# A change to a kernel

A Trainium2 kernel in Tile. Each change is traced through the code before it is run; then its result is given, and at the end why.

## The inputs

From the reference program:

~~~python
D_MODEL = 1024
BATCH = 1
SEQ = 256
DEPTH = 2
GRID_W = 64
CTX_LEN = 256
HEAD_DIM = 64
MIX_W = D_MODEL
Q_BLOCK = 128
ROPE_THETA = 10000.0
DIFF_HEADS = MIX_W // 2 // (2 * HEAD_DIM)
DIFF_QK = DIFF_HEADS * 2 * HEAD_DIM
DIFF_V = DIFF_HEADS * 2 * HEAD_DIM
GQA_HEADS = MIX_W // 2 // HEAD_DIM
GQA_KV_HEADS = max(1, GQA_HEADS // 4)
GQA_GROUP = GQA_HEADS // GQA_KV_HEADS
GQA_Q = GQA_HEADS * HEAD_DIM
GQA_KV_W = GQA_KV_HEADS * HEAD_DIM
AB_Q = DIFF_QK + GQA_Q
AB_KV = DIFF_QK + DIFF_V + 2 * GQA_KV_W
AB_OUT = DIFF_V + GQA_Q
WINDOW = 128
WIN_HEADS = MIX_W // 2 // HEAD_DIM
WIN_KV_HEADS = max(1, WIN_HEADS // 4)
WIN_GROUP = WIN_HEADS // WIN_KV_HEADS
WIN_Q = WIN_HEADS * HEAD_DIM
WIN_KV_W = WIN_KV_HEADS * HEAD_DIM
NA_HEADS = MIX_W // 2 // HEAD_DIM
NA_W = NA_HEADS * HEAD_DIM
NA_ROWS_MAX = 8
NA_COLS = 16
CD_Q = WIN_Q + NA_W
CD_KV = 2 * WIN_KV_W + 2 * NA_W
CD_OUT = WIN_Q + NA_W
N_GROUPS = 4
EXPERTS_PER_GROUP = 8
TOP_K_IN_GROUP = 2
MOE_BLOCK = 128
def setup_inputs(seed=0):
    out = dict(first_inputs(seed))
    for name, value in second_inputs(seed + 1).items():
        if name != "x":
            out[name + "_2"] = value
    return out
def setup_inputs(seed=0):
    import zlib
    import numpy as np
    out = dict(_drawn_inputs(seed))
    spreads = {}
    factors = {'mod_b': 5.454,
     'diff_lambda': 7.594,
     'diff_subln_g': 52.28,
     'gqa_qk_g': 63.425,
     'cd_w_out': 4.265,
     'win_sink': 40.815,
     'na_rpb': 51.881,
     'moe_b_group': 64.0,
     'moe_b_router': 54.472,
     'attn_sinks_2': 8.0}
    for name, (base, spread) in spreads.items():
        noise = np.random.default_rng([zlib.crc32(name.encode()), seed]).standard_normal(out[name].shape)
        drawn = base * np.exp(spread * noise) if base else spread * noise
        out[name] = jnp.asarray(drawn.astype(out[name].dtype))
    for name, factor in factors.items():
        out[name] = (out[name] * factor).astype(out[name].dtype)
    return out
~~~

## The kernel

This version passes the check below. Parts that the changes do not touch are left out, as marked.

~~~python
import math
from contextlib import ExitStack, contextmanager
import numpy as np
import concourse.bass as bass
import concourse.tile as tile
from concourse import mybir
F32 = mybir.dt.float32
F32R = mybir.dt.float32r
I32 = mybir.dt.int32
AF = mybir.ActivationFunctionType
ALU = mybir.AluOpType
AX = mybir.AxisListType
ENG = mybir.EngineType
PSUM = bass.MemoryType.PSUM
DRAM = bass.MemoryType.DRAM
P = 128
D = 1024
KT = 8
ALPHA = 4.0 ** 0.25
LN_EPS = 1e-5
RMS_EPS = 1e-6
# ... lines 22 to 27 stand in the diff
HEAD_PAIRS = [0, 4, 1, 5, 2, 6, 3, 7]
def _dense_layout():
    lay, n = {}, 0
    for name, count, half in (
        ("ab_in", 5, True), ("ab_out", 2, False), ("cd_in", 5, True), ("cd_out", 2, False),
        *((f"{s}{l}", c, h) for l in range(2) for s, c, h in (
            ("proj", 14, True), ("br_a", 1, False), ("br_b", 1, False), ("br_c", 1, False),
            ("out", 2, False), ("ffn", 11, False), ("down", 6, True))),
    ):
        lay[name] = (n, count, half)
        n += count
    return lay, n
DENSE, N_DENSE = _dense_layout()
C_IDENT, C_TRI, C_ONES, C_IOTA, C_ROPE, C_PIDX = 0, 128, 256, 384, 512, 768
C_PART, C_IOTAM = C_PIDX + 1, C_PIDX + 3
N_CONST = C_IOTAM + 2 * P
def _constants():
    c = np.zeros((P, N_CONST), np.float32)
    p = np.arange(P)
    c[:, C_IDENT:C_IDENT + P] = np.eye(P)
    c[:, C_TRI:C_TRI + P] = p[:, None] < p[None, :]
# ... lines 49 to 59 left out
    for tt in range(2):
# ... lines 61 to 68 left out
    m[0, :, 0:256] = np.where(dist >= 0, dist, BIG)
    m[0, :, 256:512] = np.where((dist >= 0) & (dist < 128), dist, BIG)
    for tt in range(2):
        dq = (tt * P + p)[:, None] - np.arange(256)[None, :]
        m[1, :, tt * 256:tt * 256 + 256] = np.where(np.abs(dq) <= 128, 0.0, -BIG)
# ... lines 74 to 78 left out
class Builder:
    def __init__(self, ctx, tc, io, stop=None):
        self.tc, self.nc, self.io, self.stop = tc, tc.nc, io, stop
        nc = self.nc
        pool = lambda **k: ctx.enter_context(tc.tile_pool(**k))
        self.cpool = pool(name="const", bufs=1)
# ... lines 85 to 91 left out
    def constants(self):
        nc = self.nc
        c = self.cpool.tile([P, N_CONST], F32, name="cst")
        nc.scalar.dma_start(c, self.io["cst"])
        self.cst = c
        self.ident = c[:, C_IDENT:C_IDENT + P]
        self.tri = c[:, C_TRI:C_TRI + P]
        self.ones = c[:, C_ONES:C_ONES + P]
        self.iota = c[:, C_IOTA:C_IOTA + P]
        self.pidx = c[:, C_PIDX:C_PIDX + 1]
        self.brow = self.cpool.tile([P, N_BROW], F32, name="brow")
        nc.scalar.dma_start(self.brow, self.io["brow"].partition_broadcast(P))
        self.lncols = self.cpool.tile([P, 16, KT], F32, name="lncols")
        nc.scalar.dma_start(self.lncols, self.io["lncols"])
        self.mhalf = self.cpool.tile([P, 16], F32, name="mhalf")
        nc.vector.memset(self.mhalf, -0.5)
    def wpiece(self, src):
        pool = self.wpool
        if self.wextra is not None and self.wcount % (WRING + self.wextra[1]) >= WRING:
# ... lines 111 to 115 left out
    def dense(self, name, i, hs):
# ... lines 117 to 119 left out
        for a in range(1 if half and i == count - 1 else 2):
            w = self.wpiece(self.io["wd"][n0 + i][:, 2048 * a:2048 * a + 2048])
            for b in range(2):
# ... lines 123 to 127 left out
                parts.append((h, lo))
# ... lines 129 to 148 left out
    def bankB(self):
        return self.bank(self.side if self.lane else "B")
# ... lines 151 to 163 left out
    def to_hilo(self, src, n, xh, xl, k0, tok, scale=None, cols=None, pool=None):
# ... lines 165 to 167 left out
        for g in range(0, n, 4):
            m = min(4, n - g)
            b = self.bankB().rearrange("p (k t) -> p k t", k=4)
            for k in range(m):
                nc.tensor.transpose(b[:, k], src[g + k], self.ident)
            h = xh[:, k0 + g:k0 + g + m, tok:tok + P]
            lo = xl[:, k0 + g:k0 + g + m, tok:tok + P]
            if cols is not None:
# ... lines 176 to 183 left out
            if scale is None:
# ... lines 185 to 190 left out
    def silu_c(self, pool):
        nc = self.nc
        cc = pool.tile([P, KT * 32], F32, name="cc")
        nc.scalar.dma_start(cc, self.io["cc"])
        th = pool.tile([P, KT * 32], F32, name="cth")
        nc.scalar.activation(th, cc, AF.Tanh, scale=0.5)
        sc = self.cpool.tile([P, KT, 32], F32, name="sc")
# ... lines 198 to 207 left out
    def mods(self, l, g, pool, ev):
# ... lines 209 to 211 left out
        nc.scalar.dma_start(mb, self.io["modb"][l, g])
        for i in range(4):
            if i:
                yield
            for kk in range(2):
                k = 2 * i + kk
                w = self.wpiece(self.io["wmod"][l, g, i][:, kk * 2048:kk * 2048 + 2048])
# ... lines 219 to 223 left out
        if g == 0:
            b = self.bankB().rearrange("p (c s) -> p c s", c=4)
            for c in range(4):
                nc.tensor.transpose(b[:, c], row[:, c * P:c * P + P], self.ident)
            v = b.rearrange("p c (j r) -> p j c r", j=4)
            for r in range(2):
                sc = self.cpool.tile([P, KT], F32, name=f"scol{l}{r}")
                sh = self.cpool.tile([P, KT], F32, name=f"hcol{l}{r}")
# ... lines 232 to 238 left out
                self.cols[l].append((sc, sh))
        elif g == 1:
            self.sh2 = self.cpool.tile([64, 512], F32, tag="sh2", name="sh2")
# ... lines 242 to 244 left out
        else:
            nc.vector.tensor_scalar(row[0:64], row[0:64], 1.0, None, ALU.add)
            gb = []
            for i in range(2):
                t = ev.tile([P, 512], F32, tag="ev", name="gb")[0:64]
                nc.scalar.dma_start(t, self.io["lnp"][l, i])
                nc.vector.tensor_tensor(t, row[0:64], t, ALU.mult)
                gb.append(t)
# ... lines 253 to 277 left out
    def rope(self, src, dst, tt, heads, pool):
# ... lines 279 to 281 left out
        cos = self.cst[:, o:o + 64].unsqueeze(1).to_broadcast([P, heads, 64])
# ... lines 283 to 286 left out
        for half in range(2):
            sn = self.cst[:, o + 64 + 32 * half:o + 96 + 32 * half].unsqueeze(1).to_broadcast([P, heads, 32])
# ... lines 289 to 291 left out
    def rms_heads(self, src, dst, heads, grow, pool):
# ... lines 293 to 298 left out
        nc.vector.tensor_reduce(ss, sq, AX.X, ALU.add)
        r = self.rsqrt(ss, 1.0 / 64, RMS_EPS, heads)
        d3 = dst.rearrange("p (h d) -> p h d", d=64)
        nc.vector.tensor_tensor(d3, s3, r.unsqueeze(2).to_broadcast([P, heads, 64]), ALU.mult)
        nc.vector.tensor_tensor(d3, d3, grow.unsqueeze(1).to_broadcast([P, heads, 64]), ALU.mult)
    def transpose_out(self, src, n, dst, scale=None):
        nc = self.nc
        b = self.bankB().rearrange("p (k t) -> p k t", k=4)
        for k in range(n):
            nc.tensor.transpose(b[:, k], src[:, k * P:k * P + P], self.ident)
        if scale is None:
# ... lines 310 to 312 left out
    def scores(self, q, k, n):
        s = []
        for i in range(2):
# ... lines 316 to 318 left out
            s.append(b)
        return s
    def softmax_pair(self, s, n, pool, sink=None):
        nc = self.nc
        mx = self.sm(2)
        for i in range(2):
            nc.vector.reduce_max(mx[:, i:i + 1], s[i][:, :n], axis=AX.X)
        if sink is not None:
# ... lines 327 to 331 left out
        for i in range(2):
            p = pool.tile([P, 512], F32, tag="p", name="p")
            nc.scalar.activation(p[:, :n], s[i][:, :n], AF.Exp, bias=nm[:, i:i + 1], accum_out=ss[:, i:i + 1])
            ps.append(p)
        if sink is not None:
# ... lines 337 to 344 left out
    def pt(self, p, n, pool, eng=0):
        nc = self.nc
        b = self.bankB().rearrange("p (k t) -> p k t", k=4)
        m = n // P
        for k in range(m):
            nc.tensor.transpose(b[:, k], p[:, k * P:k * P + P], self.ident)
# ... lines 351 to 356 left out
    def pipeline(self, units):
        last = None
        for front, back in units:
            r = front()
            if last:
                last()
            last = lambda back=back, r=r: back(*r)
        last()
# ... lines 365 to 367 left out
    def heads_out(self, out, ob, rs):
        self.nc.vector.tensor_tensor(
            out.rearrange("p c (h d) -> p c h d", h=2), ob.rearrange("p (c h d) -> p c h d", c=4, h=2),
            rs.rearrange("p (c h) -> p c h", c=4).unsqueeze(3).to_broadcast([P, 4, 2, 64]), ALU.mult)
    def project(self, sl, xh, xl, tts, cols, evac, tick=False):
        for tt in tts:
# ... lines 374 to 381 left out
    def lam(self, pool):
# ... lines 383 to 386 left out
        s = self.cpool.tile([P, 2], F32, name="lams")
        nc.vector.tensor_reduce(s, pr, AX.X, ALU.add)
        e = self.cpool.tile([P, 2], F32, name="lame")
        nc.scalar.activation(e, s, AF.Exp)
        nl = self.cpool.tile([P, 1], F32, name="nlam")
# ... lines 392 to 394 left out
        sg = self.cpool.tile([P, P], F32, name="sublng")
        nc.vector.tensor_scalar(sg, self.brow[:, B_SUBLN:B_SUBLN + P], 1.0 - _lambda_init(0), None, ALU.mult)
        self.sublng = sg
    def layer0_attention(self, ctx):
        tc, nc, io = self.tc, self.nc, self.io
# ... lines 400 to 404 left out
        with tc.tile_pool(name="xin", bufs=1) as xp:
# ... lines 406 to 409 left out
            for _ in range(4):
# ... lines 411 to 413 left out
            for tt in range(4):
                if tt == 1:
                    w0 = self.dense("ab_in", 0, hp)
                with tc.issue_after(self.wlast):
                    nc.sync.dma_start(xin[tt], io["x" if tt < 2 else "ctx"][(tt % 2) * P:(tt % 2) * P + P])
                self.to_hilo(xin[tt], KT, xh, xl, 0, tt * P, cols=self.cols[0][tt // 2], pool=ev)
        with ExitStack() as c2:
# ... lines 421 to 447 left out
            def kvg_evac(tt, acc):
# ... lines 449 to 455 left out
                self.transpose_out(t, 1, kg[:, tt * P:tt * P + P].unsqueeze(1))
            def keys(tt):
                return (0, 512) if tt < 2 else (256, 256)
            def diff(tt):
# ... lines 460 to 467 left out
                def back(h, ps, ss):
                    if h == 0:
                        st["ob"] = self.bankB()
# ... lines 471 to 482 left out
                    nc.vector.tensor_tensor(o3, b3, rs.unsqueeze(2).to_broadcast([P, 4, P]), ALU.mult)
# ... lines 484 to 486 left out
                    nc.vector.tensor_reduce(sv, sq, AX.X, ALU.add)
                    r = self.rsqrt(sv, 1.0 / P, RMS_EPS, 4)
                    nc.vector.tensor_tensor(o3, o3, r.unsqueeze(2).to_broadcast([P, 4, P]), ALU.mult)
                    nc.vector.tensor_tensor(o3, o3, self.sublng.unsqueeze(1).to_broadcast([P, 4, P]), ALU.mult)
                return [(lambda h=h: front(h), lambda *r, h=h: back(h, *r)) for h in range(4)]
            def gqa(tt):
# ... lines 493 to 497 left out
                def back(i, ps, ss):
                    if i == 0:
                        st["ob"], st["rs"] = self.bankB(), self.sm(8)
# ... lines 501 to 528 left out
    def out_and_norm(self, l, name, hp, xh, xl, ev, tts, ctx, route):
        tc, nc, io = self.tc, self.nc, self.io
# ... lines 531 to 534 left out
        def residual(i):
            def f(tt, acc):
                t = ev.tile([P, 512], F32, tag="ev", name="t")
                c = slice(i * 512, i * 512 + 512)
                hs = self.h(tt)[:, c]
                nc.vector.tensor_tensor(t, acc, rows[tt // 2][0][:, c], ALU.mult)
                nc.vector.scalar_tensor_tensor(hs, hs, ALPHA, t, ALU.mult, ALU.add)
                if i == 1:
                    finish(tt)
            return f
        def finish(tt):
            h = self.h(tt)
            self.normalize(h)
            f = tp.tile([P, D], F32, tag="f", name="f")
            nc.vector.tensor_tensor(f, h, rows[tt // 2][1], ALU.mult)
            nc.vector.tensor_tensor(f, f, rows[tt // 2][2], ALU.add)
            nc.gpsimd.dma_start(self.fbuf[tt * P:tt * P + P], f)
            route(tt, f)
        for i in range(2):
            self.project(self.dense(name, i, hp), xh, xl, tts, 512, residual(i))
    def gather(self, src, tab, c, dst):
# ... lines 556 to 561 stand in the diff
        fbuf, logits = self.fbuf, self.logits
        ybuf = self.dram.tile([2 * T, D], F32, name=f"ybuf{l}")
        def mt(shape, name, dt=F32):
# ... lines 565 to 570 stand in the diff
            nc.gpsimd.memset(xg, 0.0)
        L = logits
        g = L[:, :, 0:4]
        gmax = mt([P, nt], "gmax")
        nc.vector.tensor_reduce(gmax, g, AX.X, ALU.max)
        sub = mt([P, nt, 4], "gsub")
        gb = gmax.unsqueeze(2).to_broadcast([P, nt, 4])
        nc.vector.tensor_tensor(sub, g, gb, ALU.subtract)
        nc.scalar.activation(sub, sub, AF.Exp)
        gs = mt([P, nt], "gs")
        nc.vector.tensor_reduce(gs, sub, AX.X, ALU.add)
# ... lines 582 to 599 stand in the diff
            nc.vector.tensor_tensor(sel[:, t].rearrange("p e g -> p g e"),
                                    L[:, t, 4:36].rearrange("p (g e) -> p g e", g=4),
                                    ohg[:, t].unsqueeze(2).to_broadcast([P, 4, 8]), ALU.mult)
        ein = mt([P, nt, 8], "ein")
        nc.vector.tensor_reduce(ein, sel, AX.X, ALU.add)
        oh1, v1 = first_hot(ein, 8, "f1")
        ein2 = mt([P, nt, 8], "ein2")
        nc.vector.scalar_tensor_tensor(ein2, oh1, -BIG, ein, ALU.mult, ALU.add)
        oh2, v2 = first_hot(ein2, 8, "f2")
        E = [mt([P, nt, NE], f"E{a}") for a in range(2)]
        for a, oh in enumerate((oh1, oh2)):
            for t in range(nt):
                nc.vector.tensor_tensor(E[a][:, t].rearrange("p (g e) -> p g e", g=4),
                                        ohg[:, t].unsqueeze(2).to_broadcast([P, 4, 8]),
                                        oh[:, t].unsqueeze(1).to_broadcast([P, 4, 8]), ALU.mult)
        EE = mt([P, nt, NE], "EE")
        nc.vector.tensor_tensor(EE, E[0], E[1], ALU.add)
        EC = mt([P, nt, NE], "EC")
# ... lines 618 to 653 stand in the diff
        nc.tensor.matmul(mb[0:NE, 0:NE], lhsT=eix, rhs=uh, start=True, stop=True)
        mb2 = self.bankB()
        nc.tensor.matmul(mb2[0:NE, 0:NE], lhsT=cnt, rhs=uh, start=True, stop=True)
        meta = keep([1, 2 * NE], "meta", I32)
        nc.vector.tensor_copy(meta[:, 0:NE], mb[0:1, 0:NE])
        nc.vector.tensor_copy(meta[:, NE:2 * NE], mb2[0:1, 0:NE])
        ubase = mt([P, NE], "ubase")
        nc.vector.tensor_scalar(ubase, urow, float(T), None, ALU.mult)
        rank = self.bankB()[:, 0:nt * NE].rearrange("p (t e) -> p t e", t=nt)
        nc.tensor.matmul(rank, lhsT=self.tri, rhs=EE, start=True, stop=False)
        nc.tensor.matmul(rank, lhsT=self.ones, rhs=EC, start=False, stop=True)
        pos = mt([P, 2, nt], "pos")
        pm = mt([P, nt, NE], "pm")
        nc.vector.tensor_tensor(pm, rank, ubase.unsqueeze(1).to_broadcast([P, nt, NE]), ALU.add)
        tmp = mt([P, nt, NE], "ptmp")
        for a in range(2):
            nc.vector.tensor_tensor(tmp, E[a], pm, ALU.mult)
            nc.vector.tensor_reduce(pos[:, a], tmp, AX.X, ALU.add)
        posi = mt([P, 2, nt], "posi", I32)
        nc.vector.tensor_copy(posi, pos)
        phi, plo = [], []
        for name, c, op, out in (("hi", 7, ALU.logical_shift_right, phi), ("lo", 127, ALU.bitwise_and, plo)):
            i = mt([P, 2, nt], f"{name}i", I32)
            nc.vector.tensor_scalar(i, posi, c, None, op)
            f = mt([P, 2, nt], f"{name}f")
            nc.vector.tensor_copy(f, i)
            out.append(f)
        phi, plo = phi[0], plo[0]
        def rows_of(src):
            x = mt([P, GC], "sx")
            nc.vector.tensor_scalar(x, src, 0.0, float(1 << 16), ALU.is_equal, ALU.mult)
            nc.vector.tensor_tensor(x, x, src, ALU.add)
            return x
        GC = NE * nt
        tb, sb, qb = (self.bankB()[:, 0:GC] for _ in range(3))
        obs = {}
        for out, parts in ((tb, self.iota[:, 0:P]), (sb, self.cst[:, C_IOTAM:C_IOTAM + P]),
                           (qb, self.cst[:, C_IOTAM + P:C_IOTAM + 2 * P])):
            for t in range(nt):
                for a in range(2):
                    if out is tb:
                        tok = self.sm(1)
                        nc.vector.tensor_scalar(tok, self.pidx, float(a * T + t * P + 1), None, ALU.add)
                        obs[t, a] = mt([P, GC], f"ob{t}{a}_", F32R)
                        nc.vector.tensor_scalar(obs[t, a], self.iota[:, 0:GC], phi[:, a, t:t + 1], tok,
                                                ALU.is_equal, ALU.mult)
                    oa = rp.tile([P, P], F32R, tag="oa", name="oa", bufs=2)
                    nc.vector.tensor_scalar(oa, parts, plo[:, a, t:t + 1], None, ALU.is_equal)
                    nc.tensor.matmul(out, lhsT=oa, rhs=obs[t, a],
                                     start=t == 0 and a == 0, stop=t == nt - 1 and a == 1)
            if out is tb:
                tx = rows_of(tb)
                gx = mt([P, GC], "gx")
                nc.vector.tensor_scalar(gx, tb, float(T), float(T), ALU.is_gt, ALU.mult)
                gtab = keep([P, GC], "gtab", I32)
                nc.vector.scalar_tensor_tensor(gtab, tx, -1.0, gx, ALU.add, ALU.subtract)
                meta2 = keep([1, 2 * NE], "meta2", I32)
                nc.vector.scalar_tensor_tensor(meta2, gtab[0:1, 0:2 * NE], 0.0, meta, ALU.mult, ALU.add)
        def gather(c, xg):
            return self.gather(fbuf, gtab, c, xg)
        for u in range(AHEAD):
            self.gathered = gather(u * nt, XG[u]).ins
        stabs = [keep([P, GC], "stab", I32)]
        nc.vector.tensor_scalar(stabs[0], tx, -1.0, None, ALU.add)
        for i, b in enumerate((sb, qb)):
            sx = rows_of(b)
            nc.vector.tensor_scalar(sx, sx, -1.0, float(2 << i), ALU.add, ALU.mult)
            stabs.append(keep([P, GC], f"stab{i}", I32))
            nc.vector.tensor_scalar(stabs[-1], sx, self.cst[:, C_PART + i:C_PART + i + 1], None, ALU.add)
        e2 = mt([P, nt], "e2")
        nc.vector.tensor_tensor(e2, v2, v1, ALU.subtract)
        nc.scalar.activation(e2, e2, AF.Exp)
        den = mt([P, nt], "den")
# ... lines 727 to 731 left out
        return meta, meta2, gtab, stabs, rw, XG, ybuf
    def expert_weights(self, src):
        return [[self.wpiece(src(i, slice(2048 * a, 2048 * a + 2048))) for a in range(2)] for i in range(3)]
    def experts(self, l, nt, mp, first, meta, meta2, gtab, stabs, XG, ybuf):
        tc, nc = self.tc, self.nc
        T = nt * P
        AHEAD = len(XG)
        wm = self.io["wmoe"][l]
        def gather(c, xg):
            self.gather(self.fbuf, gtab, c, xg)
        def rows_T(xg, xT):
            for i in range(2):
                xb = self.bankB().rearrange("p (k t) -> p k t", k=4)
                for k in range(4):
                    nc.tensor.transpose(xb[:, k], xg[:, (4 * i + k) * P:(4 * i + k + 1) * P], self.ident)
                nc.vector.tensor_copy(xT[:, 4 * i:4 * i + 4], xb)
        def scatter(parts, c, ys):
            nc.gpsimd.indirect_dma_start(
                out=ybuf.rearrange("r (m d) -> (r m) d", m=1 << parts),
                out_offset=bass.IndirectOffsetOnAxis(ap=stabs[parts][:, c:c + 1], axis=0), in_=ys, in_offset=None,
                bounds_check=(2 * T << parts) - 1, oob_is_err=False)
        def w2slice(W, k, a, n):
            return W[2][k // 2][:, k % 2 * D + a:k % 2 * D + a + n]
        def wslice(W, m, k, f):
            return W[m][k // 4][:, k % 4 * 512 + f * 256:k % 4 * 512 + f * 256 + 256]
        def quarter(c, W, xT, between):
            hb = self.bankB()[:, 0:128].rearrange("p (k t) -> p k t", k=2)
            hT = mp.tile([P, 4, P], F32, tag="hT", name="hT", bufs=2)[:, 0:2, 0:64]
            acc = self.bankA()[:, 0:256]
            for k in range(KT):
                for m in range(2):
                    for f in range(2):
                        r = 64 * m + 32 * f
                        nc.tensor.matmul(acc[r:r + 32], lhsT=xT[:, k, 0:32], rhs=wslice(W, m, k, f),
# ... lines 766 to 770 left out
            for i in range(2):
                nc.tensor.transpose(hb[:, i], s[:, i * P:i * P + P], self.ident[0:64, 0:64])
            nc.vector.tensor_copy(hT, hb)
            yb = self.bankA()[:, 0:256]
            for k in range(4):
                for m in range(4):
                    nc.tensor.matmul(yb[32 * m:32 * m + 32], lhsT=hT[:, k % 2, 32 * (k // 2):32 * (k // 2) + 32],
                                     rhs=w2slice(W, k, 256 * m, 256), start=k == 0, stop=k == 3)
# ... lines 779 to 781 left out
        def half(c, W, xT, between):
            hb = self.bankB()[:, 0:256].rearrange("p (k t) -> p k t", k=4)
            hT = mp.tile([P, 4, P], F32, tag="hT", name="hT", bufs=2)
            for f in range(2):
                acc = self.bankA()[:, 0:256]
                for k in range(KT):
                    for m in range(2):
                        nc.tensor.matmul(acc[64 * m:64 * m + 64], lhsT=xT[:, k, 0:64], rhs=wslice(W, m, k, f),
# ... lines 790 to 795 left out
                for i in range(2):
                    nc.tensor.transpose(hb[:, 2 * f + i], s[:, i * P:i * P + P], self.ident[0:64, 0:64])
                nc.vector.tensor_copy(hT[:, 2 * f:2 * f + 2, 0:64], hb[:, 2 * f:2 * f + 2])
            yb = self.bankA()
            for k in range(4):
                for m in range(2):
                    nc.tensor.matmul(yb[64 * m:64 * m + 64], lhsT=hT[:, k, 0:64],
                                     rhs=w2slice(W, k, m * 512, 512), start=k == 0, stop=k == 3)
# ... lines 804 to 806 left out
        def full(c, W, xT, between):
            hb = self.bankB().rearrange("p (k t) -> p k t", k=4)
            hT = mp.tile([P, 4, P], F32, tag="hT", name="hT", bufs=2)
            for f in range(2):
                acc = [self.bankA()[:, 0:256] for _ in range(2)]
                for m in range(2):
                    for k in range(KT):
                        nc.tensor.matmul(acc[m], lhsT=xT[:, k], rhs=wslice(W, m, k, f),
                                         start=k == 0, stop=k == KT - 1)
                s = mp.tile([P, 256], F32, tag="s", name="s", bufs=2)
                nc.scalar.activation(s, acc[0], AF.Silu)
                nc.vector.tensor_tensor(s, s, acc[1], ALU.mult)
                if f == 0:
                    between()
                for i in range(2):
                    nc.tensor.transpose(hb[:, 2 * f + i], s[:, i * P:i * P + P], self.ident)
                nc.vector.tensor_copy(hT[:, 2 * f:2 * f + 2], hb[:, 2 * f:2 * f + 2])
            yb = [self.bankA() for _ in range(2)]
            for k in range(4):
                for m in range(2):
                    nc.tensor.matmul(yb[m], lhsT=hT[:, k], rhs=w2slice(W, k, m * 512, 512),
                                     start=k == 0, stop=k == 3)
            ys = mp.tile([P, D], F32, tag="y0", name="ys", bufs=2)
# ... lines 830 to 839 stand in the diff
            nc.gpsimd.memset(xe, 0.0)
# ... lines 841 to 850 stand in the diff
            if not last:
                with tc.If(after > P):
                    gather((u + 1) * nt + 1, XE[(u + 1) % 2])
            def between():
                if not last:
                    rows_T(XG[(u + 1) % AHEAD], XT[(u + 1) % 2])
            def group(g, xT):
                b = (lambda: None) if g else between
                c = u * nt + g
                with tc.If(n > P * g + 32) as more:
                    with tc.If(n > P * g + 64) as big:
                        full(c, W, xT, b)
                        if g + 1 < nt:
                            with tc.If(n > P * (g + 1)):
                                if g:
                                    gather(c + 1, XE[u % 2])
                                rows_T(XE[u % 2], XT[2])
                                group(g + 1, XT[2])
                    with big.Else():
                        half(c, W, xT, b)
                with more.Else():
                    quarter(c, W, xT, b)
            group(0, XT[u % 2])
            if not last:
                with tc.If(after > 0):
                    unit(u + 1, after)
        n0 = load(meta, NE, T)
        with tc.If(n0 > P):
            gather(1, XE[0])
        unit(0, n0)
    def combine(self, l, ybuf, rw, gates, nt, ctx):
        tc, nc, io = self.tc, self.nc, self.io
        tp = ctx.enter_context(tc.tile_pool(name=f"ct{l}", bufs=2))
        for tt in range(nt):
            y = []
            for a in range(2):
                t = tp.tile([P, D], F32, tag=f"y{a}", name="y")
                r0 = (a * nt + tt) * P
                nc.sync.dma_start(t, ybuf[r0:r0 + P])
                y.append(t)
            h = self.h(tt)
            nc.scalar.activation(y[0], y[0], AF.Copy, scale=rw[:, 0, tt:tt + 1])
            nc.vector.scalar_tensor_tensor(y[0], y[1], rw[:, 1, tt:tt + 1], y[0], ALU.mult, ALU.add)
            nc.vector.tensor_tensor(y[0], y[0], gates[tt // 2], ALU.mult)
            nc.vector.scalar_tensor_tensor(h, h, ALPHA, y[0], ALU.mult, ALU.add)
            self.normalize(h)
    def layer1_attention(self, ctx, after_inputs):
        tc, nc, io = self.tc, self.nc, self.io
# ... lines 899 to 903 left out
        for tt in range(4):
            self.to_hilo(self.h(tt), KT, xh, xl, 0, tt * P, cols=self.cols[1][tt // 2], pool=ev)
        after_inputs()
        with ExitStack() as c2:
# ... lines 908 to 915 left out
            nc.scalar.dma_start(wins, io["masks"][1])
# ... lines 917 to 928 left out
            def kvw_evac(tt, acc):
# ... lines 930 to 935 left out
                self.transpose_out(t, 1, kw[:, tt * P:tt * P + P].unsqueeze(1))
            def attend(kind, tt):
# ... lines 938 to 940 left out
                def front(i):
                    sc = self.scores(qs[:, i], kn[:, i] if kind else kw, 512)
                    for j in range(2):
                        bias = win
                        if kind:
                            bias = pp.tile([P, 256], F32, tag="nb", name="nb", bufs=4)
                            nc.gpsimd.dma_start(bias, io["nabias"][tt, 2 * i + j])
# ... lines 948 to 950 left out
                def back(i, ps, ss):
                    if i == 0:
                        st["ob"], st["rs"] = self.bankB(), self.sm(8)
# ... lines 954 to 957 left out
                        nc.vector.reciprocal(rs[:, hd:hd + 1], ss[:, j:j + 1])
                        t = self.pt(ps[j], 512, pp, j)
                        self.av(ob[:, hd * 64:hd * 64 + 64], t, [V[:, k, c:c + 64] for k in range(4)])
                    if i == 3:
                        self.heads_out(qs, ob, rs)
                        if not kind:
                            self.to_hilo([qs[:, k] for k in range(4)], 4, xh, xl, 0, tt * P)
                return [(lambda i=i: front(i), lambda *r, i=i: back(i, *r)) for i in range(4)]
            self.project(self.dense("cd_in", 0, hp), xh, xl, range(2), 512, t_evac(qn, 0.125))
            self.project(self.dense("cd_in", 1, hp), xh, xl, range(4), 512, t_evac(kn, None))
            self.project(self.dense("cd_in", 2, hp), xh, xl, range(4), 512, v_evac)
            self.pipeline(attend(1, 0) + attend(1, 1))
            with self.filling():
                self.project(self.dense("cd_in", 3, hp), xh, xl, range(2), 512, qw_evac)
            with self.filling():
                self.project(self.dense("cd_in", 4, hp), xh, xl, range(4), 256, kvw_evac)
            for tt in range(2):
                self.to_hilo([qn[:, k, tt * P:tt * P + P] for k in range(4)], 4, xh, xl, 4, tt * P)
            self.pipeline(attend(0, 0) + attend(0, 1))
        return hp, xh, xl, ev
    def router(self, l, nt, pool):
# ... lines 979 to 985 stand in the diff
            fT = pool.tile([P, KT, P], F32, tag="fT", name="fT")
            for g in range(2):
                b = self.bankB().rearrange("p (k t) -> p k t", k=4)
                for k in range(4):
                    nc.tensor.transpose(b[:, k], f[:, (4 * g + k) * P:(4 * g + k + 1) * P], self.ident)
                nc.scalar.activation(fT[:, 4 * g:4 * g + 4], b, AF.Copy)
            lb = self.bankB()
# ... lines 993 to 998 stand in the diff
            self.to_hilo(self.hlat[:, tt], KT, xh, xl, 0, tt * P,
                         cols=(self.lncols[:, i], self.lncols[:, i + 1]), pool=ev)
    def residual_rows(self, i, pool):
        rows = [self.bcast(self.io["rows"][i + j:i + j + 1], pool, name=f"ln{j}") for j in range(2)]
        for tt in range(2):
            self.gain_bias(self.hlat[:, tt], *rows, self.nc.gpsimd)
    def block2(self, l):
        tc, nc, io = self.tc, self.nc, self.io
        with ExitStack() as ctx:
            pool = lambda **k: ctx.enter_context(tc.tile_pool(**k))
            hp = pool(name=f"hi2{l}", bufs=6)
            xp = pool(name=f"xT2{l}", bufs=1)
            ev = pool(name=f"ev2{l}", bufs=5)
            def xT():
                return [xp.tile([P, KT, 256], F32R, tag=f"x{a}", name=f"x2{a}") for a in "hl"]
            xh, xl = xT()
            with ExitStack() as c1:
                self.banks(c1, **BANKS2)
                self.lane = 1
                self.take(6 + 4 * l, xh, xl, ev)
                self.mixer2(l, c1, hp, xh, xl, ev, xT)
# ... lines 1020 to 1022 left out
    def mixer2(self, l, ctx, hp, xh, xl, ev, xT):
        tc, nc, io = self.tc, self.nc, self.io
# ... lines 1025 to 1028 left out
        nc.scalar.dma_start(cw, io["convw"][l])
        with ExitStack() as c1:
# ... lines 1031 to 1040 left out
            nc.scalar.dma_start(dists, io["masks"][0])
# ... lines 1042 to 1048 left out
            def kva_evac(tt, acc):
# ... lines 1050 to 1052 left out
                self.transpose_out(t, 1, ak[:, tt * P:tt * P + P].unsqueeze(1))
# ... lines 1054 to 1068 left out
            def attend(kind, tt):
# ... lines 1070 to 1082 left out
                def back(i, ps, ss):
                    if i == 0:
                        st["ob"], st["rs"] = self.bankB(), self.sm(8)
# ... lines 1086 to 1110 left out
        mp = ctx.enter_context(tc.tile_pool(name=f"mg{l}", bufs=1))
# ... lines 1112 to 1136 left out
        for tt in range(2):
# ... lines 1138 to 1148 left out
    def ffn2(self, l, ctx, hp, ev, xT):
        tc, nc, io = self.tc, self.nc, self.io
# ... lines 1151 to 1156 left out
        if l == 1:
            rows = [self.bcast(io["rows"][14 + i:15 + i], fp, name=f"fln{i}") for i in range(2)]
# ... lines 1159 to 1167 left out
        acc = [[self.bankA() for _ in range(2)] for _ in range(2)]
        for i in range(6):
            nk = 4 if i < 5 else 2
            sl = self.dense(f"down{l}", i, hp)
            for tt in range(2):
                s = slice(tt * P, tt * P + P)
                for half in range(2):
                    for kk in range(nk):
                        k = 4 * i + kk
                        wh, wl = sl(kk * D + half * 512, 512)
                        self.mm3(acc[tt][half], gh[:, k, s], gl[:, k, s], wh, wl, k == 0, k == 21)
        for tt in range(2):
            h = self.hlat[:, tt]
            for half in range(2):
                hs = h[:, half * 512:half * 512 + 512]
                nc.vector.scalar_tensor_tensor(hs, hs, ALPHA, acc[tt][half], ALU.mult, ALU.add)
            self.normalize(h)
            if l == 1:
                self.gain_bias(h, *rows, nc.vector)
                nc.scalar.dma_start(io["out"][tt * P:tt * P + P], h)
    def moe_scope(self, l, nt):
# ... lines 1189 to 1195 stand in the diff
            nx = 7 if l == 0 else 9
# ... lines 1197 to 1202 stand in the diff
                meta, meta2, gtab, stabs, rw, XG, ybuf = self.route_tokens(l, nt, mp, rp)
                rows = [self.bcast(self.io["rows"][4 * l + i:4 * l + i + 1], gp, f"ln{i}", bp) for i in range(2)]
                gates = [self.bcast(self.mrow[l][r:r + 1, 3], gp, f"gate{r}", bp) for r in range(nt // 2)]
                with tc.issue_after(self.gathered):
                    for tt in range(nt):
# ... lines 1208 to 1214 stand in the diff
    def h(self, tt):
        return self.hlat[:, tt] if tt < 2 else self.hctx[:, tt - 2]
    def build(self):
        tc, nc, io = self.tc, self.nc, self.io
        def right(name):
            cm = tc.tile_pool(name=name, bufs=1, side="right")
            return cm, cm.__enter__().tile([P, 2, D], F32, name=name)
        with ExitStack() as ctx:
            self.banks(ctx, **BANKS0)
            hp, xh, xl, ev = self.layer0_attention(ctx)
            cm_lat, self.hlat = right("hlat")
            cm_ctx, self.hctx = right("hctx")
            for tt in range(4):
                nc.scalar.dma_start(self.h(tt), io["x" if tt < 2 else "ctx"][(tt % 2) * P:(tt % 2) * P + P])
            rp = ctx.enter_context(tc.tile_pool(name="rt0", bufs=1))
            self.out_and_norm(0, "ab_out", hp, xh, xl, ev, range(4), ctx, self.router(0, 4, rp))
        self.moe_scope(0, 4)
        with ExitStack() as ctx:
            self.banks(ctx, **BANKS1)
            hp, xh, xl, ev = self.layer1_attention(ctx, lambda: cm_ctx.__exit__(None, None, None))
            rp = ctx.enter_context(tc.tile_pool(name="rt1", bufs=1))
# ... lines 1236 to 1243 left out
def tile_kernel(tc, io, **k):
    with ExitStack() as ctx:
        Builder(ctx, tc, io, **k).build()
def _pack(w, cols):
    k, n = w.shape
    return [np.ascontiguousarray(w[:, a:a + cols].reshape(k // P, P, -1).transpose(1, 0, 2)).reshape(P, -1)
            for a in range(0, n, cols)]
def _pack_rows(w, kt):
    k, n = w.shape
    return [np.ascontiguousarray(w[a:a + kt * P].reshape(-1, P, n).transpose(1, 0, 2)).reshape(P, -1)
            for a in range(0, k, kt * P)]
def pack_inputs(inputs):
# ... lines 1256 to 1259 left out
    def put(name, tiles):
        n0, count, _ = DENSE[name]
        assert len(tiles) == count, (name, len(tiles))
        for i, t in enumerate(tiles):
            wd[n0 + i, :, :t.shape[1]] = t
# ... lines 1265 to 1300 left out
    wmoe = np.empty((2, NE, 3, P, 4096), f32)
    wmoe[:, :, 0] = a["moe_w1"].reshape(2, NE, KT, P, 512).transpose(0, 1, 3, 2, 4).reshape(2, NE, P, 4096)
    wmoe[:, :, 1] = a["moe_w3"].reshape(2, NE, KT, P, 512).transpose(0, 1, 3, 2, 4).reshape(2, NE, P, 4096)
    wmoe[:, :, 2] = a["moe_w2"].reshape(2, NE, 4, P, D).transpose(0, 1, 3, 2, 4).reshape(2, NE, P, 4096)
# ... lines 1305 to 1319 left out
    nab = np.where(inside[None], a["na_rpb"][0][:, ro, co], f32(-BIG)).astype(f32)
    nab = np.ascontiguousarray(nab.reshape(8, 2, P, 256).transpose(1, 0, 2, 3))
    cst, masks = _constants()
    return {
        "cst": cst, "masks": masks, "brow": brow[None], "rows": rows, "lncols": lncols, "lnp": lnp, "x": a["x"][0], "ctx": a["ctx"][0], "cc": cc.reshape(P, -1),
        "modb": modb, "wmod": wmod, "wd": wd, "wmoe": wmoe, "wr": wr, "convw": convw, "nabias": nab,
    }
def kernel(**inputs):
    import concourse.bacc as bacc
    from concourse.bass_utils import run_bass_kernel_spmd
    nc = bacc.Bacc("TRN2", target_bir_lowering=False, num_devices=1)
    arrays, io = {}, {}
    for name, v in pack_inputs(inputs).items():
        v = np.ascontiguousarray(v)
        arrays[f"in_{name}"] = v
        io[name] = nc.dram_tensor(f"in_{name}", v.shape, mybir.dt.from_np(v.dtype), kind="ExternalInput").ap()
    io["out"] = nc.dram_tensor("out", (256, D), F32, kind="ExternalOutput").ap()
    with context(nc) as tc:
        tile_kernel(tc, io)
    r = run_bass_kernel_spmd(nc, [arrays], core_ids=[0])
    return np.asarray(r.results[0]["out"]).reshape(1, 256, D)
~~~

## The check

Each version is built for the chip and then run in the instruction-level simulator with its race detector on. The run must end, and the outputs must be finite and agree with the reference within bounds. A version can fail by a data race, a semaphore race, a deadlock, NaN or inf, wrong values, a read of memory that it has not written, or a refusal by the build. The simulator fills memory that was never written with NaN and refuses most reads of bytes that still belong to an earlier tile. Tile gives a tile its slot at its first write; tiles of one tag take their slots in the order in which the code first writes them, while other ready work may be reordered; a deadlock over slots is found when the kernel is built.

## Change 1, to the kernel above

~~~diff
--- before.py
+++ after.py
@@ -22,6 +22,7 @@
 BIG = 1e30
 NE = 32
 WRING = 6
+MADE = "made from the routing of this launch"
 BANKS0 = {"A": 2, "T": 1, "S": 2, "B": 3}
 BANKS1 = {"A": 2, "T": 1, "S": 2, "B": 3}
 BANKS2 = {"A": 3, "S": 2, "B": 3}
@@ -556,6 +557,37 @@
         return self.nc.gpsimd.indirect_dma_start(
             out=dst, out_offset=None, in_=src, in_offset=bass.IndirectOffsetOnAxis(ap=tab[:, c:c + 1], axis=0),
             bounds_check=src.shape[0] - 1, oob_is_err=False)
+    def first_hot(self, vals, nt, n, make):
+        nc = self.nc
+        p = vals.shape[0]
+        m = make([nt], "m")
+        nc.vector.tensor_reduce(m, vals, AX.X, ALU.max)
+        eq = make([nt, n], "e")
+        nc.vector.tensor_tensor(eq, vals, m.unsqueeze(2).to_broadcast([p, nt, n]), ALU.is_equal)
+        io_b = self.iota[0:p, 64:64 + n].unsqueeze(1).to_broadcast([p, nt, n])
+        nc.vector.scalar_tensor_tensor(eq, eq, -64.0, io_b, ALU.mult, ALU.add)
+        ix = make([nt], "i")
+        nc.vector.tensor_reduce(ix, eq, AX.X, ALU.min)
+        oh = make([nt, n], "o")
+        io_0 = self.iota[0:p, 0:n].unsqueeze(1).to_broadcast([p, nt, n])
+        nc.vector.tensor_tensor(oh, io_0, ix.unsqueeze(2).to_broadcast([p, nt, n]), ALU.is_equal)
+        return oh, m, ix
+    def pick(self, l, L, pool):
+        nc = self.nc
+        def hot(vals, n, name):
+            return self.first_hot(vals, 1, n, lambda s, x: pool.tile([1, *s], F32, name=f"pk{name}{x}{l}"))
+        ohg, _, gi = hot(L[:, :, 0:4], 4, "g")
+        sel = pool.tile([1, 8, 4], F32, name=f"pksel{l}")
+        nc.vector.tensor_tensor(sel.rearrange("p e g -> p g e"), L[:, 0, 4:36].rearrange("p (g e) -> p g e", g=4),
+                                ohg[:, 0].unsqueeze(2).to_broadcast([1, 4, 8]), ALU.mult)
+        ein = pool.tile([1, 1, 8], F32, name=f"pkein{l}")
+        nc.vector.tensor_reduce(ein[:, 0], sel, AX.X, ALU.add)
+        self.picked = self.cpool.tile([1, 2], I32, tag="picked", name="picked")
+        for a in range(2):
+            oh, _, ei = hot(ein, 8, a)
+            nc.vector.scalar_tensor_tensor(self.picked[:, a:a + 1], gi, 8.0, ei, ALU.mult, ALU.add)
+            if a == 0:
+                nc.vector.scalar_tensor_tensor(ein, oh, -BIG, ein, ALU.mult, ALU.add)
     def route_tokens(self, l, nt, mp, rp):
         tc, nc, io = self.tc, self.nc, self.io
         T = nt * P
@@ -565,6 +597,13 @@
             return rp.tile(shape, dt, name=f"{name}{l}")
         def keep(shape, name, dt=F32):
             return mp.tile(shape, dt, name=f"{name}{l}")
+        units = mt([NE, NE], "units")
+        nc.vector.tensor_copy(units, self.iota[0:NE, 0:NE])
+        nc.vector.memset(units[:, 0:1], -1.0)
+        lift = mt([P, 2, NE], "lift")
+        for a in range(2):
+            nc.vector.tensor_scalar(lift[:, a], self.ones[:, 0:NE], self.ident[:, 0:1], float(4096 >> a),
+                                    ALU.mult, ALU.mult)
         AHEAD = 3
         XG = [keep([P, D], f"xg{i}_") for i in range(AHEAD)]
         for xg in XG:
@@ -582,18 +621,7 @@
         gw = mt([P, nt], "gw")
         nc.vector.reciprocal(gw, gs)
         def first_hot(vals, n, name):
-            m = mt([P, nt], name + "m")
-            nc.vector.tensor_reduce(m, vals, AX.X, ALU.max)
-            eq = mt([P, nt, n], name + "e")
-            nc.vector.tensor_tensor(eq, vals, m.unsqueeze(2).to_broadcast([P, nt, n]), ALU.is_equal)
-            io_b = self.iota[:, 64:64 + n].unsqueeze(1).to_broadcast([P, nt, n])
-            nc.vector.scalar_tensor_tensor(eq, eq, -64.0, io_b, ALU.mult, ALU.add)
-            ix = mt([P, nt], name + "i")
-            nc.vector.tensor_reduce(ix, eq, AX.X, ALU.min)
-            oh = mt([P, nt, n], name + "o")
-            io_0 = self.iota[:, 0:n].unsqueeze(1).to_broadcast([P, nt, n])
-            nc.vector.tensor_tensor(oh, io_0, ix.unsqueeze(2).to_broadcast([P, nt, n]), ALU.is_equal)
-            return oh, m
+            return self.first_hot(vals, nt, n, lambda s, x: mt([P, *s], name + x))[:2]
         ohg, _ = first_hot(g, 4, "fg")
         sel = mt([P, nt, 8, 4], "sel")
         for t in range(nt):
@@ -618,36 +646,39 @@
         nc.vector.memset(EC[:, 0], 0.0)
         for t in range(1, nt):
             nc.vector.tensor_tensor(EC[:, t], EC[:, t - 1], EE[:, t - 1], ALU.add)
-        cb = self.bankB()
-        cnt_ps = cb[0:NE, 0:NE]
+        cnt_ps, size_ps, srow = (self.bankB()[0:NE, 0:NE] for _ in range(3))
         for t in range(nt):
             nc.tensor.matmul(cnt_ps, lhsT=EE[:, t], rhs=self.ones[:, 0:NE], start=t == 0, stop=t == nt - 1)
         cnt = mt([NE, NE], "cnt")
         nc.vector.tensor_copy(cnt, cnt_ps)
-        crow = self.bankB()[0:NE, 0:NE]
-        for t in range(nt):
-            nc.tensor.matmul(crow, lhsT=self.ones[:, 0:NE], rhs=EE[:, t], start=t == 0, stop=t == nt - 1)
-        before = mt([NE, NE - 1], "before")
-        others = crow[:, 1:NE]
-        nc.vector.tensor_scalar(before, self.iota[0:NE, 1:NE], self.pidx[0:NE], None, ALU.is_lt)
-        nc.vector.scalar_tensor_tensor(before, others, cnt[:, 0:1], before, ALU.is_equal, ALU.mult)
-        nc.vector.scalar_tensor_tensor(before, others, cnt[:, 0:1], before, ALU.is_gt, ALU.add)
+        for out in (size_ps, srow):
+            for t in range(nt + 2):
+                x = EE[:, t] if t < nt else E[t - nt][:, 0]
+                y = self.ones[:, 0:NE] if t < nt else lift[:, t - nt]
+                w, m = (x, y) if out is size_ps else (y, x)
+                nc.tensor.matmul(out, lhsT=w, rhs=m, start=t == 0, stop=t == nt + 1)
+        size = mt([NE, 1], "size")
+        nc.vector.tensor_copy(size, size_ps[:, 0:1])
+        before = mt([NE, NE], "before")
+        nc.vector.tensor_scalar(before, self.iota[0:NE, 0:NE], self.pidx[0:NE], None, ALU.is_lt)
+        nc.vector.scalar_tensor_tensor(before, srow, size, before, ALU.is_equal, ALU.mult)
+        nc.vector.scalar_tensor_tensor(before, srow, size, before, ALU.is_gt, ALU.add)
         rn = mt([NE, 2], "rn")
         nc.vector.tensor_reduce(rn[:, 0:1], before, AX.X, ALU.add)
-        used = mt([NE, NE - 1], "used")
-        nc.vector.tensor_scalar(used, others, 0.0, None, ALU.is_gt)
+        used = mt([NE, NE], "used")
+        nc.vector.tensor_scalar(used, srow, 0.0, None, ALU.is_gt)
         nc.vector.tensor_reduce(rn[:, 1:2], used, AX.X, ALU.add)
         uc = mt([NE, 1], "uc")
+        nc.vector.tensor_scalar(rn, rn, -2.0, None, ALU.add)
         nc.vector.scalar_tensor_tensor(uc, rn[:, 1:2], -1.5, rn[:, 0:1], ALU.add, ALU.subtract)
         nc.vector.tensor_tensor(uc, uc, rn[:, 0:1], ALU.min)
-        nc.vector.tensor_scalar(uc, uc, 2.0, 2.0, ALU.mult, ALU.add)
-        nc.vector.tensor_scalar(uc, self.pidx[0:NE], 0.0, uc, ALU.is_gt, ALU.mult)
+        nc.vector.tensor_scalar(uc, uc, 2.0, 3.0, ALU.mult, ALU.add)
         uh = mt([NE, NE], "uh")
-        nc.vector.tensor_scalar(uh, self.iota[0:NE, 0:NE], uc, None, ALU.is_equal)
+        nc.vector.tensor_scalar(uh, units, uc, None, ALU.is_equal)
         eix = mt([NE, NE], "eix")
         nc.vector.tensor_scalar(eix, self.ones[0:NE, 0:NE], self.pidx[0:NE], None, ALU.mult)
         ua = mt([NE, P], "ua")
-        nc.vector.tensor_scalar(ua, self.ones[0:NE], uc, None, ALU.mult)
+        nc.vector.tensor_scalar(ua, self.ones[0:NE], uc, 0.0, ALU.mult, ALU.max)
         urow = self.bankB()[:, 0:NE]
         nc.tensor.matmul(urow, lhsT=ua, rhs=self.ident[0:NE, 0:NE], start=True, stop=True)
         mb = self.bankB()
@@ -830,10 +861,9 @@
             nc.scalar.activation(ys[:, 0:512], yb[0], AF.Copy)
             nc.vector.tensor_copy(ys[:, 512:1024], yb[1])
             scatter(0, c, ys)
-        made = "made from the counts of this launch"
         def load(src, i, hi, **k):
             return nc.values_load(src[0:1, i:i + 1], min_val=0, max_val=hi,
-                                  skip_runtime_bounds_check_because=made, **k)
+                                  skip_runtime_bounds_check_because=MADE, **k)
         XE = [mp.tile([P, D], F32, name=f"xe{i}_{l}") for i in range(2)]
         XT = [mp.tile([P, KT, P], F32, name=f"xt{i}_{l}") for i in range(3)]
         for xe in XE:
@@ -841,10 +871,11 @@
         rows_T(XG[0], XT[0])
         def unit(u, n):
             last = u == NE - 1
-            W = first
-            if u:
-                e = [load(m, u, NE - 1, engines=[ENG.SP]) for m in ([meta, meta2] if u == 1 else [meta2])]
-                W = self.expert_weights(lambda i, c: wm[bass.ds(e[0 if i < 2 else -1], 1), i, :, c].rearrange("e p c -> p (e c)"))
+            if u > 1:
+                e = load(meta2, u, NE - 1, engines=[ENG.SP])
+                W = self.expert_weights(lambda i, c: wm[bass.ds(e, 1), i, :, c].rearrange("e p c -> p (e c)"))
+            else:
+                W = first[u]
             if u + AHEAD < NE:
                 gather((u + AHEAD) * nt, XG[u % AHEAD])
             after = None if last else load(meta2 if u else meta, NE + u + 1, T)
@@ -979,7 +1010,7 @@
         nc, io = self.nc, self.io
         wr = pool.tile([P, KT, 36], F32, name=f"wr{l}")
         nc.scalar.dma_start(wr, io["wr"][l])
-        self.logits = self.cpool.tile([P, nt, 36], F32, name=f"logits{l}")
+        self.logits = self.cpool.tile([P, 4, 36], F32, tag="logits", name="logits")[:, 0:nt]
         self.fbuf = self.dram.tile([nt * P, D], F32, name=f"fbuf{l}")
         lg = self.logits
         def route(tt, f):
@@ -993,6 +1024,8 @@
             for k in range(KT):
                 nc.tensor.matmul(lb[:, 0:36], lhsT=fT[:, k], rhs=wr[:, k], start=k == 0, stop=k == KT - 1)
             nc.vector.tensor_tensor(lg[:, tt], lb[:, 0:36], self.brow[:, B_BR + 36 * l:B_BR + 36 * l + 36], ALU.add)
+            if tt == 0:
+                self.pick(l, lg[0:1, 0:1], pool)
         return route
     def take(self, i, xh, xl, ev):
         for tt in range(2):
@@ -1189,7 +1222,12 @@
         tc = self.tc
         with ExitStack() as ctx:
             pool = lambda **k: ctx.enter_context(tc.tile_pool(**k))
-            first = self.expert_weights(lambda i, c: self.io["wmoe"][l, 0, i, :, c])
+            picked = [self.nc.values_load(self.picked[0:1, a:a + 1], min_val=0, max_val=NE - 1, engines=[ENG.SP],
+                                          skip_runtime_bounds_check_because=MADE) for a in range(2)]
+            def first(a):
+                return self.expert_weights(
+                    lambda i, c: self.io["wmoe"][l, bass.ds(picked[a], 1), i, :, c].rearrange("e p c -> p (e c)"))
+            W = [first(0)]
             self.banks(ctx, A=4, B=4)
             gp = pool(name=f"mrows{l}", bufs=1)
             mp = pool(name=f"moe{l}", bufs=1)
@@ -1197,6 +1235,7 @@
             cw = ExitStack()
             self.wextra = (cw.enter_context(tc.tile_pool(name=f"wx{l}", bufs=nx)), nx)
             self.wcount = WRING
+            W.append(first(1))
             with ExitStack() as c0:
                 rp = c0.enter_context(tc.tile_pool(name=f"route{l}", bufs=1))
                 bp = c0.enter_context(tc.tile_pool(name=f"mtmp{l}", bufs=2))
@@ -1208,7 +1247,7 @@
                         self.gain_bias(self.h(tt), *rows, self.nc.gpsimd)
             with ExitStack() as c1:
                 ep = c1.enter_context(tc.tile_pool(name=f"ex{l}", bufs=1))
-                self.experts(l, nt, ep, first, meta, meta2, gtab, stabs, XG, ybuf)
+                self.experts(l, nt, ep, W, meta, meta2, gtab, stabs, XG, ybuf)
             self.wextra = None
             cw.close()
             self.combine(l, ybuf, rw, gates, nt, ctx)
~~~

### Trace

1. The hunks in order.
- `MADE`: a string moved to module level.
- `first_hot` becomes a method with partition count `p` and also returns `ix`.
- New `pick`: 1-partition tiles in the router pool, and `self.picked` [1,2] I32 in `cpool`, tag "picked".
- `route_tokens`: new `units` [32,32] and `lift` [128,2,32] in `rp`.
- The inner `first_hot` calls the method.
- Three B banks `cnt_ps`, `size_ps`, `srow`; `before` and `used` widen to 32 columns; `rn`, `uc`, `uh`, `ua` get new arithmetic.
- `experts`: units 0 and 1 take `first[u]`; later units load from `meta2`.
- `router`: `logits` shares one tag; `pick` runs at `tt == 0`.
- `moe_scope`: two SP register loads, `first(0)` before the banks, `first(1)` after `wx{l}` opens.

2. Does `pick` choose the experts that `route_tokens` gives token 0? It reads `lg[0:1, 0:1]`, just written by `tensor_tensor(lg[:, tt], ...)`. In `first_hot`, `eq*-64 + iota[64:64+n]` gives j at a maximum and j+64 elsewhere, so `ix` is the first maximum's index. `sel`, `ein` and the `-BIG` masking repeat the instructions of `route_tokens` on the same values. Result: `picked[0] = 8*gi + e1`, `picked[1] = 8*gi + e2`. `E[a]` is laid out `(g e)` with g=4, so its hot column is the same number. The names `pkgm`, `pk0m`, `pk1m` and so on are distinct, so no slot is shared. `ein` is rewritten in place only after `hot(ein, 8, 0)` has read it. All operands start at partition 0. An I32 output of `scalar_tensor_tensor` holding integers below 32 is exact.

3. Shared tags in `cpool` (bufs=1). "logits" of layer 1 needs the release of layer 0's tile, whose last readers are in `route_tokens(0)`, long before `router(1)` writes. Layer 1 views `[:, 0:2]`, and `L = logits` is that view, so columns 2 and 3 are never read. "picked" of layer 0 is last read by the loads at the head of `moe_scope(0)`. No cycle forms.

4. `lift`: `ones * ident[:,0:1] * (4096 >> a)` is 4096 (a=0) or 2048 (a=1) on partition 0 and zero elsewhere. For `size_ps`, trips t<nt give `EE[:,t].T @ ones`, the count per expert. Trip nt gives `E[0][:,0].T @ lift[:,0]`, 4096 for expert picked[0]. Trip nt+1 gives 2048 for picked[1]. Shapes are [128,32] by [128,32]. `srow` swaps operands and holds the same sizes along the free axis. Counts are at most T = 512, so picked[0] ranks 0 and picked[1] ranks 1. Each group has `start=t == 0` and its own bank. `moe_scope` opens `B=4`; three are live, released by the `cnt` copy, the `size` copy and `used`. None of these readers needs a later bank, so `urow`, `mb`, `mb2` only queue behind them. Each vector instruction takes one PSUM tensor, `srow`; `size` is an SBUF pointer scalar.

5. The unit numbers. `before[i,j] = (srow>size) + (srow==size)*(j<i)`, so the row sum is the rank R, unique over 32 experts. U is the number of used experts. After `-2.0`: r = R-2, n = U-2, and `uc = 2*min(n-1.5-r, r) + 3`.
- R=0: r=-2, and n+0.5 is larger, so uc=-1. `units[:,0] = -1` matches; `ua` clamps it to 0.
- R=1: r=-1, uc=1.
- R=2: r=0, uc=3 when n≥2. With n=1 the minimum is -0.5 and uc=2.
- Last used, r=n-1: minimum -0.5, uc=2.
The two branches give 2r+3 (odd) and 2(n-r) (even). For n=30: r=14 gives min(14.5,14)=14, uc=31; r=15 gives min(13.5,15), uc=30; r=29 gives 2. Units 2..31 are each taken once. For n=5: r=0 gives 3, r=1 gives 5, r=2 gives min(1.5,2), uc=6, r=3 gives 4, r=4 gives 2; units 2..6 are contiguous, as the `after > 0` chain requires.

6. Unused experts have r≥n. At r=n: `2*(-1.5)+3 = 0`; `units` holds no 0, so no match. At r=n+1, uc=-2, and further values are even and negative, never -1. So `uh` has no row for them, and `mb`, `mb2` stay right. `ua` gives them base 0, multiplied by `E[a]` = 0 in `tmp`. This is what the `units` memset closes. Columns of `meta` beyond U are zero sums.

7. Unit 0 and unit 1 always have at least token 0, so `after > 0` holds at u=0 and unit 1 runs with `first[1]`. `n0` and `after` come from `cnt`, without the lift. Positions `uc*T + rank` stay below 32*T as before.

8. Does the weight ring hold `first(1)` until unit 1? Each call takes 6 pieces. `wpiece` sends a piece to `wextra` when `wcount % (WRING + nx) >= WRING`. `first(0)` runs before `wextra` is set and takes the 6 slots of `wpool`. Then `wcount = WRING`. The counting lines of `wpiece` are left out; the printed condition gives the following for one count per piece. Layer 0, nx=7, modulus 13: counts 6..11 are `first(1)`, all in `wx0`. Unit 2 takes count 12 (seventh `wx0` slot) and 13..17 (`wpool`, freed by unit 0's matmuls). Unit 3 takes 18 (`wpool`) and 19..23 (`wx0`, freed by unit 1). Layer 1, modulus 15: counts 6..11 in `wx1`, unit 2 takes 12..14 there and 15..17 in `wpool`. This is the sequence unit 1 had before; only its issue moved earlier. Every reuse depends on a unit at least two back.

9. The moved loads now stand outside the `tc.If(after > 0)` whose body reads them; `first` already crossed `If` bodies in the same way through `group`. Both destinations are fresh or released slots, and `first(1)` needs no release from unit 0. The pool `wx{l}` is entered two lines above `W.append(first(1))`, and `cw.close()` follows `experts`.

10. SP queue. The loads of `picked` depend on `pick`, which depends on `route(0)` inside `out_and_norm`. Could SP stall on them ahead of the second `ab_out` weight? `finish(0)` runs in `residual(1)`, after `self.dense(name, 1, hp)` is traced, so those DMAs are earlier in the trace and do not depend on `picked`. The two registers live on SP across pool openings, in straight-line code. `wmoe[l, bass.ds(..), i, :, c]` has the same form as `wm[bass.ds(e, 1), i, :, c]`, with index in 0..31. The removed `meta` load for u=1 takes no needed ordering with it.

11. Space: `units`, `lift` and the `pick` tiles add well under 1 KiB per partition; the totals cannot be formed from the printed lines.

12. No step reached a fault. The riskiest new accesses are the early weight loads indexed by `picked`, closed by the lift of step 4 and `memset(units[:, 0:1], -1.0)`, and the ring order closed by `self.wcount = WRING` before `W.append(first(1))`. The forecast is a pass.

Verdict before the run: it passes the check (chance of passing: 80 in 100).

### Result

The version deadlocked.

~~~text
DeadlockException: Deadlock detected!
Tile w_5235 (needed by I-5231, BassTileConditionalBlock from kernel.py::906) is waiting for a slot of tag 'w' (without tag= or offset=, a tile's tag is its name) of pool 'wx0' (bufs=7); only 6 of that tag's slots are held (by w_3121, w_3123, w_3125, w_3127, w_3129, w_3131), but this control-flow block can't start until as many are free as its body uses.
If the tiles on a line above must be live at the same time, raise bufs= for their tag or give some of them another tag.
  line 1376, in kernel: with context(nc) as tc:
~~~

## Trying a fix

The message says that a conditional block cannot start: tag 'w' of pool 'wx0' has bufs=7, and six slots are held by w_3121 to w_3131. Six tiles match `W.append(first(1))`, the line that set this off; they take counts 6 to 11. Their readers are unit 1's matmuls, inside the `tc.If(after > 0)` of unit 0. That body also nests units 2 onward, in a further `tc.If(after > 0)`: count 12 takes the seventh slot, and 19 to 23 take five others, so the block around unit 2 waits for the ring's slots while the six are still held. `wx1` has the same cycle with nine slots. One repair is to let unit 1 run outside the first `tc.If(after > 0)`, so that it finishes before any such block. Token 0 fills unit 1, so it needs no condition; this keeps the early load and the ring.

~~~diff
--- before.py
+++ after.py
@@ -903,5 +903,7 @@
                     quarter(c, W, xT, b)
             group(0, XT[u % 2])
-            if not last:
+            if u == 0:
+                unit(1, after)
+            elif not last:
                 with tc.If(after > 0):
                     unit(u + 1, after)
~~~

Unit 1's `group` blocks read the six tiles but create no tile of tag 'w'. They end before the first `tc.If(after > 0)`, now around unit 2, so both rings can be free when it starts, in both layers. Token 0's second expert gives unit 1 at least one row, so dropping the condition changes no result. No space or tile is added. The remaining risk is a second fault, in space or in the early loads, that the deadlock hid. Chance of passing: 83 in 100.

The patched version passed the check.

The pass confirms that letting unit 1 run ahead of the first block that allocates 'w' tiles cures the fault; the patched version was not run on a chip. The counts 6 to 11, 12 and 19 to 23 rest on the left-out counting lines of `wpiece`. The early loads and the ring stay, and only unit 1's condition goes. The same line serves `wx1`, whose deadlock was not shown separately.

## Why change 1 failed

The rule that decides the case comes from the message: as the message puts it, this control-flow block can't start until as many slots of tag 'w' are free as its body uses. A tile allocated outside a block and last read inside it can still be held when a nested block that does not read it is to start: here the six, at the block around unit 2.

In the passing kernel `wx0` was empty at that block, and `first` was read by `group(0, ...)` ahead of it. The objection is Tile's slot rule at build time; the ring order in the code has no cycle of its own.

On a chip. The build stops while the instructions are being ordered, so no program exists and nothing reaches a chip.

The trace in hindsight. Step 9 went wrong: "`first` already crossed `If` bodies in the same way through `group`." The `If` blocks in `group` read `W` but allocate no 'w' tile, while the block `tc.If(after > 0)` also calls `expert_weights` for every later unit. The step checked that the early loads find slots, not that the block around unit 2 can start while they hold them.

Step 8 had the numbers, and its counts recount correctly from its stated assumption of one count per piece. But "only its issue moved earlier" misses that the allocation moved across the block boundary, and reuse was treated instruction by instruction. Step 12 carries the error on where it calls the ring order "closed by `self.wcount = WRING`": that line decides which slots the pieces take, not whether the block can start while they are held.

Step 7 holds and makes the repair valid. Steps 5 and 6 recount correctly, and the patched version's pass showed no second fault.

To carry over. When an allocation is hoisted out of a `tc.If` whose body still reads the tile, check whether that body, nested blocks included, allocates from the same pool tag. Compare the slots left free at the entry of a nested block that does not read the hoisted tiles with what its body uses, counting the hoisted tiles as held.
